# A change to a kernel

A Trainium2 kernel in Tile. Each change is traced through the code before it is run; then its result is given, and at the end why.

## The inputs

From the reference program:

~~~python
D_MODEL = 1024
BATCH = 1
SEQ = 512
DEPTH = 2
RET_HEADS = 4
RET_QK_W = D_MODEL // 2
RET_V_W = D_MODEL
RET_QK_DIM = RET_QK_W // RET_HEADS
RET_V_DIM = RET_V_W // RET_HEADS
RET_CHUNK = 128
ROPE_BASE = 10000.0
SB_HEADS = 8
SB_W = D_MODEL // 2
SB_HEAD_DIM = SB_W // SB_HEADS
SB_BLOCK = 128
SSM_W = D_MODEL // 2
SSM_GROUP = 16
SSM_GROUPS = SSM_W // SSM_GROUP
SSM_STATE = 64
DT_MIN = 1e-3
DT_MAX = 1e-1
EPS = 1e-6
IN_SIZES = (RET_QK_W, RET_QK_W, RET_V_W, RET_V_W,
            SB_W, SB_W, SB_W, SB_W,
            SSM_W, SSM_W,
            D_MODEL, D_MODEL, D_MODEL)
IN_W = sum(IN_SIZES)
kernel_name = "hybrid_retention_stickbreak_s5_gated"
F32 = jnp.float32
_drawn_inputs = setup_inputs
def setup_inputs(seed: int = 0) -> dict:
    key = jax.random.key(seed)
    ks = jax.random.split(key, 24)
    L = DEPTH
    def nrm(k, shape, std):
        return jax.random.normal(k, shape, F32) * std
    def gain(k, shape):
        return 1.0 + 0.05 * jax.random.normal(k, shape, F32)
    n_idx = jnp.arange(SSM_STATE, dtype=F32)
    a_re = -0.5 + 0.01 * jax.random.normal(ks[8], (L, SSM_GROUPS, SSM_STATE), F32)
    a_im = math.pi * n_idx + 0.01 * jax.random.normal(ks[9], (L, SSM_GROUPS, SSM_STATE), F32)
    log_dt = jax.random.uniform(ks[10], (L, SSM_GROUPS), F32, math.log(DT_MIN), math.log(DT_MAX))
    return {
        "x": jax.random.normal(ks[0], (BATCH, SEQ, D_MODEL), F32),
        "norm_g": gain(ks[1], (L, D_MODEL)),
        "w_in": nrm(ks[2], (L, D_MODEL, IN_W), D_MODEL ** -0.5),
        "ret_q_norm": gain(ks[3], (L, RET_QK_DIM)),
        "ret_k_norm": gain(ks[4], (L, RET_QK_DIM)),
        "ret_out_norm": gain(ks[5], (L, RET_V_W)),
        "sb_q_norm": gain(ks[6], (L, SB_HEAD_DIM)),
        "sb_k_norm": gain(ks[7], (L, SB_HEAD_DIM)),
        "ssm_a_re": a_re,
        "ssm_a_im": a_im,
        "ssm_log_dt": log_dt,
        "ssm_b_re": nrm(ks[11], (L, SSM_GROUPS, SSM_STATE, SSM_GROUP), (2 * SSM_GROUP) ** -0.5),
        "ssm_b_im": nrm(ks[12], (L, SSM_GROUPS, SSM_STATE, SSM_GROUP), (2 * SSM_GROUP) ** -0.5),
        "ssm_c_re": nrm(ks[13], (L, SSM_GROUPS, SSM_GROUP, SSM_STATE), SSM_STATE ** -0.5),
        "ssm_c_im": nrm(ks[14], (L, SSM_GROUPS, SSM_GROUP, SSM_STATE), SSM_STATE ** -0.5),
        "ssm_d": nrm(ks[15], (L, SSM_W), 1.0),
        "ssm_w_glu": nrm(ks[16], (L, SSM_W, SSM_W), SSM_W ** -0.5),
        "ssm_b_glu": nrm(ks[17], (L, SSM_W), 0.01),
        "proj_a": nrm(ks[18], (L, RET_V_W, D_MODEL), RET_V_W ** -0.5),
        "proj_b": nrm(ks[19], (L, SB_W, D_MODEL), SB_W ** -0.5),
        "proj_c": nrm(ks[20], (L, SSM_W, D_MODEL), SSM_W ** -0.5),
        "w_out": nrm(ks[21], (L, D_MODEL, D_MODEL), D_MODEL ** -0.5),
    }
def setup_inputs(seed=0):
    import zlib
    import numpy as np
    out = dict(_drawn_inputs(seed))
    spreads = {}
    factors = {'ret_q_norm': 2.697,
     'sb_q_norm': 8.0,
     'sb_k_norm': 7.893,
     'ssm_a_re': 64.0,
     'ssm_a_im': 34.568,
     'ssm_log_dt': 35.36,
     'ssm_b_re': 49.016,
     'ssm_b_im': 48.352,
     'ssm_c_re': 48.824,
     'ssm_c_im': 49.096,
     'ssm_b_glu': 61.674}
    for name, (base, spread) in spreads.items():
        noise = np.random.default_rng([zlib.crc32(name.encode()), seed]).standard_normal(out[name].shape)
        drawn = base * np.exp(spread * noise) if base else spread * noise
        out[name] = __import__('jax').numpy.asarray(drawn.astype(out[name].dtype))
    for name, factor in factors.items():
        out[name] = (out[name] * factor).astype(out[name].dtype)
    return out
~~~

## The kernel

This version passes the check below. Parts that the changes do not touch are left out, as marked.

~~~python
import math
from contextlib import ExitStack
import numpy as np
import concourse.bass as bass
from concourse import mybir
from concourse._compat import with_exitstack
from concourse.masks import make_identity
F32 = mybir.dt.float32
F32R = mybir.dt.float32r
BF16 = mybir.dt.bfloat16
AF = mybir.ActivationFunctionType
ALU = mybir.AluOpType
PSUM = bass.MemoryType.PSUM
P = 128
L = 2
S = 512
D = 1024
NT = 4
EPS = 1e-6
NU = 98
RET_H = 4
SIZES = dict(rq=512, rk=512, rv=1024, rz=1024, sq=512, sk=512, sv=512, sz=512, cu=512, cz=512, ga=1024, gb=1024, gc=1024)
COL = {}
# ... lines 24 to 27 left out
PAR = {}
NPAR = 0
# ... lines 30 to 33 left out
    PAR[_n] = (NPAR, _s)
    NPAR += _s
CST = {}
NCST = 0
# ... lines 38 to 40 left out
def _tm(w, c0):
    a = w[:, c0 : c0 + 512].reshape(4, 2, P, 512)
    return a.transpose(0, 2, 1, 3).reshape(4, P, 1024)
def _cm(w, c0):
    return w[:, c0 : c0 + 128].reshape(8, P, 128).transpose(1, 0, 2).reshape(1, P, 1024)
def _cm2(w, c0):
    return w[:, c0 : c0 + 256].reshape(4, P, 2, 128).transpose(1, 2, 0, 3).reshape(1, P, 1024)
def _layout(i):
    f = np.float32
    W = np.empty((L, NU, P, 1024), f)
# ... lines 51 to 72 left out
    for l in range(L):
        def put(n, a):
            c, s = PAR[n]
            par[l, :, c : c + s] = a
        def gp(a):
            a = a.reshape((16, P) + a.shape[2:])
            return np.swapaxes(a, 0, 1).reshape(P, -1)
# ... lines 80 to 84 left out
        put("skg", np.tile(i["sb_k_norm"][l], 2)[:, None])
# ... lines 86 to 94 left out
        put("dsk", np.tile(i["ssm_d"][l].reshape(16, 32).T, (4, 1)))
# ... lines 96 to 99 left out
    def put(n, a):
        o, s = CST[n]
        c[:, o : o + s] = np.asarray(a, f).reshape(P, s)
# ... lines 103 to 119 left out
def trunk(ctx: ExitStack, tc, x_in, w_in, par_in, bc_in, ng_in, cst_in, out):
    nc = tc.nc
    TT, TS, STT = nc.vector.tensor_tensor, nc.vector.tensor_scalar, nc.vector.scalar_tensor_tensor
    GT, GS = nc.gpsimd.tensor_tensor, nc.gpsimd.tensor_scalar
    ACT = nc.scalar.activation
    MM = nc.tensor.matmul
    const = ctx.enter_context(tc.tile_pool(name="const", bufs=1))
    wp = ctx.enter_context(tc.tile_pool(name="wp", bufs=5))
    bp = ctx.enter_context(tc.tile_pool(name="bp", bufs=48))
    sp = ctx.enter_context(tc.tile_pool(name="sp", bufs=8))
    dp = ctx.enter_context(tc.tile_pool(name="dp", bufs=1, space=bass.MemoryType.DRAM))
    ps_mm = ctx.enter_context(tc.tile_pool(name="ps_mm", bufs=3, space=PSUM))
    ps_sm = ctx.enter_context(tc.tile_pool(name="ps_sm", bufs=5, space=PSUM))
    def bt(name, dt=F32, shape=(P, 512)):
        return bp.tile(list(shape), dt, tag="b", name=name)
    def st(name, n):
        return sp.tile([P, n], F32, tag="s", name=name, padded_shape=[P, 32])
    def pmm():
        return ps_mm.tile([P, 512], F32, tag="mm", name="mm")
    def psm(name):
        return ps_sm.tile([P, 512], F32, tag="sm", name=name)
    cst = const.tile([P, NCST], F32, name="cst")
    ident = const.tile([P, P], F32, name="ident")
    identb = const.tile([P, P], BF16, name="identb")
    negm = const.tile([P, P], BF16, name="negm")
    mhalf = const.tile([P, 32], F32, name="mhalf")
    zero1 = const.tile([P, 1], F32, name="zero1")
    hh = const.tile([P, 8, S], F32R, name="hh")
    hl = const.tile([P, 8, S], F32R, name="hl")
    x1 = dp.tile([S, D], F32, name="x1")
    def C(n):
        o, s = CST[n]
        return cst[:, o : o + s]
# ... lines 153 to 160 left out
    def rsqrt_mean(out_, ssum, n, eps, cols):
        t = st("ms", cols)
        with tc.high_priority():
            GS(out=t, in0=ssum, scalar1=1.0 / n, scalar2=eps, op0=ALU.mult, op1=ALU.add)
            GT(out=out_, in0=t, in1=mhalf[:, :cols], op=ALU.pow)
    def split(src, name, shape):
        h = bt(name + "h", F32R, shape)
        l = bt(name + "l", F32R, shape)
        ACT(h, src, AF.Copy)
        TT(out=l, in0=src, in1=h.bitcast(F32), op=ALU.subtract)
        return h, l
    def weights(l):
        for u in range(NU):
            raw = wp.tile([P, 1024], F32, tag="raw", name="raw", bufs=2)
            nc.sync.dma_start(out=raw, in_=w_in[l, u])
            wh = wp.tile([P, 1024], F32R, tag="wh", name="wh")
            wl = wp.tile([P, 1024], F32R, tag="wl", name="wl")
            ACT(wh, raw, AF.Copy)
            TT(out=wl, in0=raw, in1=wh.bitcast(F32), op=ALU.subtract)
            yield wh, wl
    def three(ps, a, b, first, last):
        MM(ps, a[0], b[0], start=first, stop=False)
        MM(ps, a[0], b[1], start=False, stop=False)
        MM(ps, a[1], b[0], start=False, stop=last)
    def hblock(k, t):
        return hh[:, k, t * P : t * P + P], hl[:, k, t * P : t * P + P]
    def hstride(k, t):
        return hh[:, k, t : S : 4], hl[:, k, t : S : 4]
    def channel_major(w, rhs, nk, off=0):
        ps = pmm()
        for k in range(nk):
            sl = slice(off + 128 * k, off + 128 * k + 128)
            three(ps, (w[0][:, sl], w[1][:, sl]), rhs(k), k == 0, k == nk - 1)
        return ps
    def hrhs(k):
        return hh[:, k, :], hl[:, k, :]
    def normalise(t, xh, gB):
        xn = [bt("xn0"), bt("xn1")]
        ss, rs = st("ss", 2), st("rs", 1)
        for c in range(2):
            STT(out=xn[c], in0=xh[c], scalar=1.0, in1=xh[c], op0=ALU.mult, op1=ALU.mult, accum_out=ss[:, c : c + 1])
        GT(out=ss[:, 0:1], in0=ss[:, 0:1], in1=ss[:, 1:2], op=ALU.add)
        rsqrt_mean(rs, ss[:, 0:1], D, EPS, 1)
        for g in range(2):
            STT(out=xn[g], in0=xh[g], scalar=rs, in1=gB[g], op0=ALU.mult, op1=ALU.mult)
            pt = psm("xT")
            for q in range(4):
                nc.tensor.transpose(pt[:, q * P : q * P + P], xn[g][:, q * P : q * P + P], ident)
            p3 = pt.rearrange("p (q t) -> p q t", q=4)
            dh = hh[:, 4 * g : 4 * g + 4, t * P : t * P + P]
            dl = hl[:, 4 * g : 4 * g + 4, t * P : t * P + P]
            ACT(dh, p3, AF.Copy)
            TT(out=dl, in0=p3, in1=dh.bitcast(F32), op=ALU.subtract)
    def load_gain(l):
        gB = [bt("gB0"), bt("gB1")]
        for c in range(2):
            nc.scalar.dma_start(out=gB[c], in_=ng_in[l, 512 * c : 512 * c + 512].partition_broadcast(P))
        return gB
# ... lines 219 to 224 left out
    nc.scalar.dma_start(out=cst, in_=cst_in)
    pars = []
    for l in range(L):
        pl = const.tile([P, NPAR], F32, name=f"par{l}")
        nc.scalar.dma_start(out=pl, in_=par_in[l])
        pars.append(pl)
    NS = L * 16
    kt = {}
    def kc(n, cols=NS):
        kt[n] = const.tile([P, cols], F32, name=n)
        return kt[n]
    def small(n):
        return st(n, NS)
    def lay(ap):
        return ap.rearrange("p (l g) -> p l g", l=L)
    are, aim, dt_ = kc("are"), kc("aim"), kc("dt")
    for l in range(L):
        for n, dst in (("are", are), ("aim", aim), ("ldt", dt_)):
            o, s = PAR[n]
            nc.gpsimd.tensor_copy(out=dst[:, 16 * l : 16 * l + 16], in_=pars[l][:, o : o + s])
    mag, th, kk = kc("mag"), kc("th"), kc("kk")
    ACT(dt_, dt_, AF.Exp)
    TT(out=mag, in0=dt_, in1=are, op=ALU.mult)
    ACT(mag, mag, AF.Exp)
    TT(out=th, in0=dt_, in1=aim, op=ALU.mult)
    MAGIC = float(1.5 * 2**23)
    two_pi = 2 * math.pi
    C1 = 6.28125
    C2 = float(np.round((two_pi - C1) * 2**20) / 2**20)
    C3 = float(np.float32(two_pi - C1 - C2))
    TS(out=kk, in0=th, scalar1=1.0 / two_pi, scalar2=MAGIC, op0=ALU.mult, op1=ALU.add)
    TS(out=kk, in0=kk, scalar1=MAGIC, scalar2=None, op0=ALU.subtract)
    for c in (C1, C2, C3):
        STT(out=th, in0=kk, scalar=-c, in1=th, op0=ALU.mult, op1=ALU.add)
    sh, ch, ah = kc("sh"), kc("ch"), kc("ah")
    TS(out=th, in0=th, scalar1=0.5, scalar2=math.pi / 2, op0=ALU.mult, op1=ALU.min)
    TS(out=th, in0=th, scalar1=-math.pi / 2, scalar2=None, op0=ALU.max)
    STT(out=ah, in0=th, scalar=-1.0, in1=th, op0=ALU.mult, op1=ALU.max)
    TS(out=ah, in0=ah, scalar1=-1.0, scalar2=math.pi / 2, op0=ALU.mult, op1=ALU.add)
    ACT(sh, th, AF.Sin)
    ACT(ch, ah, AF.Sin)
    cs, sn = kc("cs"), kc("sn")
    STT(out=sn, in0=sh, scalar=2.0, in1=ch, op0=ALU.mult, op1=ALU.mult)
    STT(out=cs, in0=sh, scalar=-2.0, in1=sh, op0=ALU.mult, op1=ALU.mult)
    TS(out=cs, in0=cs, scalar1=1.0, scalar2=None, op0=ALU.add)
    def cmul(o_re, o_im, a_re, a_im, b_re, b_im, tmp, eng=None):
        e = TT if eng is None else eng
        t1, t2, t3 = tmp
        e(out=t1, in0=a_re, in1=b_re, op=ALU.mult)
        e(out=t2, in0=a_im, in1=b_im, op=ALU.mult)
        e(out=t3, in0=a_re, in1=b_im, op=ALU.mult)
        e(out=o_re, in0=t1, in1=t2, op=ALU.subtract)
        e(out=t1, in0=a_im, in1=b_re, op=ALU.mult)
        e(out=o_im, in0=t3, in1=t1, op=ALU.add)
    def cm(o, a, b):
        cmul(o[0], o[1], a[0], a[1], b[0], b[1], (small("m1"), small("m2"), small("m3")))
    pw_re, pw_im = kc("pw_re", NS * 5), kc("pw_im", NS * 5)
    pw = [pw_re.rearrange("p (g e) -> p g e", e=5), pw_im.rearrange("p (g e) -> p g e", e=5)]
    def pwr(e):
        return pw[0][:, :, e], pw[1][:, :, e]
    nc.gpsimd.memset(pw[0][:, :, 0], 1.0)
    nc.gpsimd.memset(pw[1][:, :, 0], 0.0)
    TT(out=pwr(1)[0], in0=mag, in1=cs, op=ALU.mult)
    TT(out=pwr(1)[1], in0=mag, in1=sn, op=ALU.mult)
    den, nr, co_re, co_im = kc("den"), kc("nr"), kc("co_re"), kc("co_im")
    t1, t2 = small("t1"), small("t2")
    TT(out=t1, in0=are, in1=are, op=ALU.mult)
    TT(out=t2, in0=aim, in1=aim, op=ALU.mult)
    TT(out=den, in0=t1, in1=t2, op=ALU.add)
    nc.vector.reciprocal(out=den, in_=den)
    TS(out=nr, in0=pwr(1)[0], scalar1=-1.0, scalar2=None, op0=ALU.add)
    t1, t2 = small("t1"), small("t2")
    TT(out=t1, in0=nr, in1=are, op=ALU.mult)
    TT(out=t2, in0=pwr(1)[1], in1=aim, op=ALU.mult)
    TT(out=t1, in0=t1, in1=t2, op=ALU.add)
    TT(out=co_re, in0=t1, in1=den, op=ALU.mult)
    t1, t2 = small("t1"), small("t2")
    TT(out=t1, in0=pwr(1)[1], in1=are, op=ALU.mult)
    TT(out=t2, in0=nr, in1=aim, op=ALU.mult)
    TT(out=t1, in0=t1, in1=t2, op=ALU.subtract)
    TT(out=co_im, in0=t1, in1=den, op=ALU.mult)
    for e, (a, b) in {2: (1, 1), 3: (2, 1), 4: (2, 2)}.items():
        cm(pwr(e), pwr(a), pwr(b))
    r4 = kc("r4")
    TT(out=r4, in0=mag, in1=mag, op=ALU.mult)
    TT(out=r4, in0=r4, in1=r4, op=ALU.mult)
    u2, u4 = (kc("u2r"), kc("u2i")), (kc("u4r"), kc("u4i"))
    cm(u2, (cs, sn), (cs, sn))
    cm(u4, u2, u2)
    fine = [kc("fr", NS * 8).rearrange("p (g b) -> p g b", b=8), kc("fi", NS * 8).rearrange("p (g b) -> p g b", b=8)]
    coar = [kc("cr", NS * 16).rearrange("p (g b) -> p g b", b=16), kc("ci", NS * 16).rearrange("p (g b) -> p g b", b=16)]
    dbl = [bt(f"dbl{i}")[:, : NS * 8] for i in range(3)]
    def doubling(tab, n0, n, step):
        s = n0
        while s < n:
            m = min(s, n - s)
            tmp = [d[:, : NS * m].rearrange("p (g b) -> p g b", b=m) for d in dbl]
            sr, si = step(s)
            cmul(
                tab[0][:, :, s : s + m], tab[1][:, :, s : s + m], tab[0][:, :, 0:m], tab[1][:, :, 0:m],
                sr.to_broadcast([P, NS, m]), si.to_broadcast([P, NS, m]), tmp,
            )
            s += m
    for i in range(2):
        nc.vector.tensor_copy(out=fine[i][:, :, 0:1], in_=u4[i].unsqueeze(2))
    doubling(fine, 1, 8, lambda s: (fine[0][:, :, s - 1 : s], fine[1][:, :, s - 1 : s]))
    nc.gpsimd.memset(coar[0][:, :, 0:1], 1.0)
    nc.gpsimd.memset(coar[1][:, :, 0:1], 0.0)
    for i in range(2):
        nc.vector.tensor_copy(out=coar[i][:, :, 1:2], in_=fine[i][:, :, 7:8])
    s = 2
    while s < 16:
        h = s // 2
        tmp = [d[:, :NS].rearrange("p (g b) -> p g b", b=1) for d in dbl]
        q = [coar[i][:, :, h : h + 1] for i in range(2)]
        cmul(coar[0][:, :, s : s + 1], coar[1][:, :, s : s + 1], q[0], q[1], q[0], q[1], tmp)
        m = s - 1
        tmp = [d[:, : NS * m].rearrange("p (g b) -> p g b", b=m) for d in dbl]
        cmul(
            coar[0][:, :, s + 1 : s + 1 + m], coar[1][:, :, s + 1 : s + 1 + m],
            coar[0][:, :, 1 : 1 + m], coar[1][:, :, 1 : 1 + m],
            coar[0][:, :, s : s + 1].to_broadcast([P, NS, m]), coar[1][:, :, s : s + 1].to_broadcast([P, NS, m]), tmp,
        )
        s *= 2
    pn = []
    for i in range(2):
        t = kc(f"pn{i}", NS * 5)
        GS(out=t, in0=kt["pw_re" if i == 0 else "pw_im"], scalar1=-1.0, scalar2=1.0, op0=ALU.mult, op1=ALU.mult)
        pn.append(t.rearrange("p (g e) -> p g e", e=5))
    def v3(ap, n=32):
        return ap.rearrange("p (g m) -> p g m", m=n)
    def v4(ap):
        return ap.rearrange("p (g j m) -> p g j m", g=4, j=4)
    def PRL(l, n):
        o, s = PAR[n]
        return pars[l][:, o : o + s]
    class Coef:
        def __init__(self, l):
            self.l = l
            self.q = [None] * 4
            self.gen = self.emit()
            self.ready = -1
        def upto(self, q):
            while self.ready < q:
                next(self.gen)
        def step(self):
            next(self.gen, None)
        def emit(self):
            l = self.l
            bri, cri = bt("bri"), bt("cri")
            nc.scalar.dma_start(out=bri, in_=bc_in[l, 0])
            nc.scalar.dma_start(out=cri, in_=bc_in[l, 1])
            bbt, tbt = bt("bb"), [bt("tb0"), bt("tb1")]
            def g16(ap):
                return ap.rearrange("p (g m) -> p g m", m=16)
            def half(ap, h):
                return ap.rearrange("p (g h m) -> p g h m", h=2, m=16)[:, :, h, :]
            def col(n):
                return kt[n][:, 16 * l : 16 * l + 16].unsqueeze(2).to_broadcast([P, 16, 16])
            bb = [g16(bbt[:, 0:256]), g16(bbt[:, 256:512])]
            tb = [g16(tbt[0][:, 0:256]), g16(tbt[0][:, 256:512]), g16(tbt[1][:, 0:256])]
            cmul(bb[0], bb[1], g16(bri[:, 0:256]), g16(bri[:, 256:512]), col("co_re"), col("co_im"), tb, GT)
            yield
            gpm = C("gpm")
            bbx, cx = [bt("bbxr"), bt("bbxi")], [bt("cxr"), bt("cxi")]
            for h in range(2):
                for dst, src in (
                    (bbx[0], bb[0]), (bbx[1], bb[1]), (cx[0], g16(cri[:, 0:256])), (cx[1], g16(cri[:, 256:512])),
                ):
                    GS(out=half(dst, h), in0=src, scalar1=gpm[:, h : h + 1], scalar2=1.0, op0=ALU.mult, op1=ALU.mult)
            yield
            for q in range(4):
                yield from self.quarter(q, bbx, cx)
        def quarter(self, q, bbx, cx):
            l = self.l
            p0 = 16 * l + 4 * q
            def power(tab, rev):
                a = tab[:, p0 : p0 + 4, :]
                a = a[:, :, 0:4][:, :, ::-1] if rev else a[:, :, 1:5]
                return a.unsqueeze(3).to_broadcast([P, 4, 4, 32])
            def mat(ap):
                return v3(ap)[:, 4 * q : 4 * q + 4, :].unsqueeze(2).to_broadcast([P, 4, 4, 32])
            def sub(ap):
                return v3(ap)[:, 4 * q : 4 * q + 4, :]
            ab = [bt("abr"), bt("abi")]
            tm = [bt(f"ct{i}") for i in range(3)]
            cmul(
                v4(ab[0]), v4(ab[1]), mat(bbx[0]), mat(bbx[1]), power(pw[0], True), power(pw[1], True),
                [v4(x) for x in tm], GT,
            )
            yield
            win = []
            for i in range(2):
                pt = psm("winT")
                for p in range(4):
                    nc.tensor.transpose(pt[:, p * P : p * P + P], ab[i][:, p * P : p * P + P], ident)
                w = bt(f"win{i}")
                ACT(w, pt, AF.Copy)
                win.append(w)
            ca = [sp.tile([P, 4, 5, 32], F32, tag="ca", name=f"ca{i}", bufs=4) for i in range(2)]
            tm = [bt(f"ct{i}") for i in range(2)]
            nc.gpsimd.tensor_copy(out=ca[0][:, :, 0, :], in_=sub(cx[0]))
            GS(out=ca[1][:, :, 0, :], in0=sub(cx[1]), scalar1=-1.0, scalar2=1.0, op0=ALU.mult, op1=ALU.mult)
            GT(out=v4(tm[0]), in0=mat(cx[0]), in1=power(pw[0], False), op=ALU.mult)
            GT(out=v4(tm[1]), in0=mat(cx[1]), in1=power(pn[1], False), op=ALU.mult)
            GT(out=ca[0][:, :, 1:5, :], in0=v4(tm[0]), in1=v4(tm[1]), op=ALU.add)
            yield
            tm = [bt(f"ct{i}") for i in range(2)]
            GT(out=v4(tm[0]), in0=mat(cx[1]), in1=power(pn[0], False), op=ALU.mult)
            GT(out=v4(tm[1]), in0=mat(cx[0]), in1=power(pn[1], False), op=ALU.mult)
            GT(out=ca[1][:, :, 1:5, :], in0=v4(tm[0]), in1=v4(tm[1]), op=ALU.add)
            ddg = sp.tile([P, 4, 32], F32, tag="ddg", name="ddg", bufs=2)
            GT(
                out=ddg, in0=C("irep").unsqueeze(1).to_broadcast([P, 4, 32]),
                in1=PRL(l, "dsk")[:, 4 * q : 4 * q + 4].unsqueeze(2).to_broadcast([P, 4, 32]), op=ALU.mult,
            )
            mt = bt("mt")
            nc.gpsimd.memset(mt, 0.0)
            yield
            pk = psm("pk")
            for p in range(4):
                r = slice(32 * p, 32 * p + 32)
                c = slice(128 * q + 32 * p, 128 * q + 32 * p + 32)
                for i in range(2):
                    MM(
                        pk[r, 0:P], bbx[i][:, c], ca[i][:, p, 0:4, :].rearrange("p a b -> p (a b)"),
                        start=i == 0, stop=False,
                    )
                MM(pk[r, 0:32], ident[:, 0:32], ddg[:, p, :], start=False, stop=True)
            for i in range(4):
                for p in range(4):
                    dst = mt[32 * i : 32 * i + 32, p * P + 32 * i : p * P + P]
                    src = pk[32 * p : 32 * p + 32, 0 : P - 32 * i]
                    if p % 2:
                        ACT(dst, src, AF.Copy)
                    else:
                        nc.vector.tensor_copy(out=dst, in_=src)
            yield
            T = [bt("Tr"), bt("Ti")]
            tm = [bt(f"ct{i}") for i in range(3)]
            def v816(ap):
                return ap.rearrange("p (g a b) -> p g a b", g=4, a=16)
            def A(i):
                return coar[i][:, p0 : p0 + 4, :].unsqueeze(3).to_broadcast([P, 4, 16, 8])
            def B(i):
                return fine[i][:, p0 : p0 + 4, :].unsqueeze(2).to_broadcast([P, 4, 16, 8])
            cmul(v816(T[0]), v816(T[1]), A(0), A(1), B(0), B(1), [v816(x) for x in tm], GT)
            self.q[q] = win, ca, mt, T
            self.ready = q
            yield
    coefs = [Coef(l) for l in range(L)]
    def weave(mains, sides, n=1):
        for m in mains:
            m()
            for _ in range(n):
                while sides:
                    try:
                        next(sides[0])
                        break
                    except StopIteration:
                        sides.pop(0)
    def drain(sides):
        while sides:
            for _ in sides.pop(0):
                pass
    def layer(l, last):
        def PR(n):
            return PRL(l, n)
        coef = coefs[l]
        ws = weights(l)
        def token_major(lhs, evac):
            units = []
            def piece(t):
                if not units:
                    units.extend(next(ws) for _ in range(4))
                ps = pmm()
                for k in range(8):
                    w = units[k // 2]
                    sl = slice(512 * (k % 2), 512 * (k % 2) + 512)
                    three(ps, lhs(k, t), (w[0][:, sl], w[1][:, sl]), k == 0, k == 7)
                evac(t, ps)
            return [lambda t=t: piece(t) for t in range(NT)]
        sq = [[bt(f"sq{t}{h}") for h in range(2)] for t in range(NT)]
        sk = [bt(f"sk{i}") for i in range(4)]
        sv = [bt(f"sv{t}") for t in range(NT)]
        def sb_norm(ps):
            s2 = bt("sq2")
            ACT(s2, ps, AF.Square)
            ss, rs = st("sbss", 8), st("sbrs", 8)
            nc.vector.tensor_reduce(out=ss, in_=v3(s2, 64), axis=mybir.AxisListType.X, op=ALU.add)
            rsqrt_mean(rs, ss, 64, EPS, 8)
            qn = bt("sbn")
            TT(out=v3(qn, 64), in0=v3(ps, 64), in1=rs.unsqueeze(2).to_broadcast([P, 8, 64]), op=ALU.mult)
            pt = psm("sbT")
            for i in range(4):
                nc.tensor.transpose(pt[:, i * P : i * P + P], qn[:, i * P : i * P + P], ident)
            return pt
        def sq_evac(t, ps):
            pt = sb_norm(ps)
            for h in range(2):
                TS(out=sq[t][h], in0=pt, scalar1=PR("sqg")[:, h : h + 1], scalar2=0.125, op0=ALU.mult, op1=ALU.mult)
        def sk_evac(t, ps):
            pt = sb_norm(ps)
            for i in range(4):
                ACT(sk[i][:, t * P : t * P + P], pt[:, i * P : i * P + P], AF.Copy, scale=PR("skg"))
        U = [bt(f"U{q}") for q in range(4)]
        def cu_evac(j, ps):
            for q in range(4):
                ACT(
                    U[q].rearrange("p (g j m) -> p g j m", g=4, j=4)[:, :, j, :],
                    ps[:, q * P : q * P + P].rearrange("p (g m) -> p g m", g=4), AF.Copy,
                )
        g = [None] * 4
        def ssm(q):
# ... lines 539 to 562 left out
            G = [bt("Gr"), bt("Gi")]
# ... lines 564 to 569 left out
            H = [bt("Hr"), bt("Hi")]
            for i in range(2):
                nc.gpsimd.memset(v3(H[i], P)[:, :, 0:1], 0.0)
            def sh0(ap):
                return v3(ap, P)[:, :, 0:127]
            def sh1(ap):
                return v3(ap, P)[:, :, 1:128]
# ... lines 577 to 585 left out
            ysb = bt("ysb")
            ACT(ysb.rearrange("p (j g m) -> p g j m", j=4, g=4), v4(py), AF.Copy)
            yield
            pt = psm("yT")
            for j in range(4):
                nc.tensor.transpose(pt[:, j * P : j * P + P], ysb[:, j * P : j * P + P], ident)
            y = bt("y")
            ACT(y.rearrange("p (c j) -> p j c", j=4), pt.rearrange("p (j c) -> p j c", j=4), AF.Copy)
            u, sg = bt("gu"), bt("gs")
            ACT(u, y, AF.Square, scale=math.sqrt(0.044715))
            STT(out=u, in0=u, scalar=1.0, in1=y, op0=ALU.add, op1=ALU.mult)
            ACT(sg, u, AF.Sigmoid, scale=2.0 * math.sqrt(2.0 / math.pi))
            TT(out=y, in0=y, in1=sg, op=ALU.mult)
            g[q] = y
            yield
        def silu(name, dst):
            def piece(m):
                ps = channel_major(next(ws), hrhs, 8)
                sg = bt(name)
                ACT(sg, ps, AF.Sigmoid)
                TT(out=sg, in0=ps, in1=sg, op=ALU.mult)
                dst[m] = sg
            return [lambda m=m: piece(m) for m in range(len(dst))]
        acc = [None] * 8
        def merge(ys, nk, first, done=None):
            sigs = {}
            unit = []
            def gate(m):
                ps = channel_major(next(ws), hrhs, 8)
                sigs[m] = bt("gate")
                ACT(sigs[m], ps, AF.Sigmoid)
            def proj(m):
                if nk == 8:
                    ps = channel_major(next(ws), lambda k: ys[k], 8)
                else:
                    if m % 2 == 0:
                        unit[:] = [next(ws)]
                    ps = channel_major(unit[0], lambda k: ys[k], 4, 512 * (m % 2))
                sg = sigs.pop(m)
                TT(out=sg, in0=ps, in1=sg, op=ALU.mult)
                if first:
                    acc[m] = sg
                else:
                    TT(out=acc[m], in0=acc[m], in1=sg, op=ALU.add)
                if done is not None:
                    done[m] = split(acc[m], "mg", (P, 512))
            pieces = []
            for m in range(0, 8, 2):
                pieces += [lambda m=m: gate(m), lambda m=m: gate(m + 1), lambda m=m: proj(m), lambda m=m: proj(m + 1)]
            return pieces
# ... lines 636 to 640 left out
            def scores(ps, off, h, b):
                n = 128 * (b + 1)
                MM(ps[:, off : off + n], sq[b][h][:, pair * P : pair * P + P], kT[:, 0:n], start=True, stop=False)
                MM(ps[:, off + n - P : off + n], identb, negm, start=False, stop=True)
            def weights_of(ps, segs):
                kp, sg = bt("kp"), bt("sg")
                ACT(kp, ps, AF.Sigmoid, scale=-1.0)
                ACT(sg, ps, AF.Sigmoid)
                for off, n in segs:
                    v = kp[:, off + 1 : off + n][:, ::-1]
                    nc.vector.tensor_tensor_scan(v, v, zero1.to_broadcast([P, n - 1]), 1.0, ALU.mult, ALU.add)
                TT(out=sg[:, 0:511], in0=sg[:, 0:511], in1=kp[:, 1:512], op=ALU.mult)
                return sg
            def wblk(h, b, kb):
                if b == 0:
                    return w02[h][:, kb * P : kb * P + P]
                if b == 1:
                    return w1[:, 256 * h + kb * P : 256 * h + kb * P + P]
                if b == 2:
                    return w02[h][:, 128 + kb * P : 128 + kb * P + P]
                return w3[h][:, kb * P : kb * P + P]
# ... lines 662 to 740 left out
        def rv_evac(c):
            def evac(t, ps):
                rv[t][c] = bt("rv")
                ACT(rv[t][c], ps, AF.Copy)
            return evac
        state = [None, None]
        def ret_chunk(n):
# ... lines 748 to 754 left out
            for c in range(2):
# ... lines 756 to 780 left out
                TT(out=v3(ytok[n][c], 256), in0=v3(po, 256), in1=rs.unsqueeze(2).to_broadcast([P, 2, 256]), op=ALU.mult)
                yield
        ya = [None] * 8
        def rz(m):
            ps = channel_major(next(ws), hrhs, 8)
            sg = bt("rz")
            ACT(sg, ps, AF.Sigmoid)
            STT(out=sg, in0=ps, scalar=PR("rog")[:, m : m + 1], in1=sg, op0=ALU.mult, op1=ALU.mult)
            pt = psm("yaT")
            for t in range(NT):
                nc.tensor.transpose(
                    pt[:, t * P : t * P + P], ytok[t][m // 4][:, (m % 4) * P : (m % 4) * P + P], ident
                )
            TT(out=sg, in0=pt, in1=sg, op=ALU.mult)
            ya[m] = split(sg, "ya", (P, 512))
        def coef_steps(c):
            while c.ready < 3:
                c.step()
                yield
        side_c = [coef_steps(coef)]
        weave(token_major(hblock, sq_evac) + token_major(hstride, cu_evac), side_c)
        ssms = [ssm(q) for q in range(4)]
        weave(token_major(hblock, sk_evac) + token_major(hblock, lambda t, ps: ACT(sv[t], ps, AF.Copy)), ssms, 2)
        zc, zb = [None] * 4, [None] * 4
        weave(silu("cz", zc) + silu("sz", zb), ssms, 2)
        drain(ssms)
        sbs = [sb_pair(i) for i in range(4)]
        weave([], sbs)
        gs = [None] * 4
        yc = [None] * 4
        glu_w = []
        def glu(m):
# ... lines 813 to 815 left out
            if m % 2 == 0:
                glu_w[:] = [next(ws)]
            ps = channel_major(glu_w[0], lambda k: gs[k], 4, 512 * (m % 2))
            sg = bt("glu")
            ACT(sg, ps, AF.Sigmoid, bias=PR("bglu")[:, m : m + 1])
# ... lines 821 to 823 left out
        weave([lambda m=m: glu(m) for m in range(4)], sbs)
# ... lines 825 to 831 left out
        def yb_split():
            for m in range(4):
                TT(out=sbo[m], in0=sbo[m], in1=zb[m], op=ALU.mult)
                yb[m] = split(sbo[m], "yb", (P, 512))
                yield
        rets = [yb_split()]
        weave(token_major(hblock, rv_evac(0)) + token_major(hblock, rv_evac(1)), rets)
        drain(rets)
        rets = [ret_chunk(n) for n in range(NT)]
        weave(merge(yb, 4, False), rets)
        drain(rets)
        weave([lambda m=m: rz(m) for m in range(8)], [])
        mg = [None] * 8
        mains = merge(ya, 8, False, mg)
        weave(mains[:12], [])
        if not last:
            coefs[l + 1].upto(0)
        weave(mains[12:], [])
        gB = None if last else load_gain(l + 1)
        src = x_in if l == 0 else x1
        dst = out if last else x1
        xh = [[None] * 2 for _ in range(NT)]
        for c in range(2):
# ... lines 855 to 858 left out
            def res_evac(t, ps, c=c, cc=cc):
                TT(out=xh[t][c], in0=ps, in1=xh[t][c], op=ALU.add)
                nc.scalar.dma_start(out=dst[t * P : t * P + P, cc], in_=xh[t][c])
                if c == 1 and not last:
                    normalise(t, xh[t], gB)
            weave(token_major(lambda k, t: tuple(m[:, t * P : t * P + P] for m in mg[k]), res_evac), [])
    coefs[0].upto(0)
    for l in range(L):
        layer(l, l == L - 1)
_INS = ["x", "w", "par", "bc", "ng", "cst"]
def kernel(**inputs):
    import concourse.bacc as _bacc
    import concourse.tile as _tile
    from concourse.bass_utils import run_bass_kernel_spmd as _run
    ins = _layout({k: np.asarray(v) for k, v in inputs.items()})
    nc = _bacc.Bacc("TRN2", target_bir_lowering=False, num_devices=1)
    arrays, args = {}, []
    for name in _INS:
        a = np.ascontiguousarray(ins[name])
        arrays[f"in_{name}"] = a
        args.append(nc.dram_tensor(f"in_{name}", a.shape, mybir.dt.from_np(a.dtype), kind="ExternalInput").ap())
    args.append(nc.dram_tensor("out_0", (S, D), F32, kind="ExternalOutput").ap())
    with _tile.TileContext(nc) as tc:
        trunk(tc, *args)
    r = _run(nc, [arrays], core_ids=[0])
    return r.results[0]["out_0"].reshape(1, S, D)
~~~

## The check

Each version is built for the chip and then run in the instruction-level simulator with its race detector on. The run must end, and the outputs must be finite and agree with the reference within bounds. A version can fail by a data race, a semaphore race, a deadlock, NaN or inf, wrong values, a read of memory that it has not written, or a refusal by the build. The simulator fills memory that was never written with NaN and refuses most reads of bytes that still belong to an earlier tile. Tile gives a tile its slot at its first write; tiles of one tag take their slots in the order in which the code first writes them, while other ready work may be reordered; a deadlock over slots is found when the kernel is built. The race detector takes semaphore waits and drains, with what follows from them, as order. Queue order serves between TensorE's matmuls and transposes, except in the row-tile case below; on another engine it does not order a compute instruction's write after an earlier compute instruction's read, whatever the distance. It also counts as data races, when nothing orders them, two engines on one PSUM bank and 32-partition quadrant, reads included; two matmuls from different row tiles of one tiling mode into one bank and quadrant; and two Pool instructions in which different Q7 cores both read or both write the same 16 partitions, the cores being counted from each operand's start partition. A wait on an engine's compute instruction covers its earlier compute instructions. Most reads of SBUF or PSUM bytes last written under another tensor's name are refused, padding included.

## Change 1, to the kernel above

~~~diff
--- before.py
+++ after.py
@@ -238,35 +238,12 @@
     def lay(ap):
         return ap.rearrange("p (l g) -> p l g", l=L)
     are, aim, dt_ = kc("are"), kc("aim"), kc("dt")
-    for l in range(L):
-        for n, dst in (("are", are), ("aim", aim), ("ldt", dt_)):
-            o, s = PAR[n]
-            nc.gpsimd.tensor_copy(out=dst[:, 16 * l : 16 * l + 16], in_=pars[l][:, o : o + s])
-    mag, th, kk = kc("mag"), kc("th"), kc("kk")
-    ACT(dt_, dt_, AF.Exp)
-    TT(out=mag, in0=dt_, in1=are, op=ALU.mult)
-    ACT(mag, mag, AF.Exp)
-    TT(out=th, in0=dt_, in1=aim, op=ALU.mult)
-    MAGIC = float(1.5 * 2**23)
-    two_pi = 2 * math.pi
-    C1 = 6.28125
-    C2 = float(np.round((two_pi - C1) * 2**20) / 2**20)
-    C3 = float(np.float32(two_pi - C1 - C2))
-    TS(out=kk, in0=th, scalar1=1.0 / two_pi, scalar2=MAGIC, op0=ALU.mult, op1=ALU.add)
-    TS(out=kk, in0=kk, scalar1=MAGIC, scalar2=None, op0=ALU.subtract)
-    for c in (C1, C2, C3):
-        STT(out=th, in0=kk, scalar=-c, in1=th, op0=ALU.mult, op1=ALU.add)
-    sh, ch, ah = kc("sh"), kc("ch"), kc("ah")
-    TS(out=th, in0=th, scalar1=0.5, scalar2=math.pi / 2, op0=ALU.mult, op1=ALU.min)
-    TS(out=th, in0=th, scalar1=-math.pi / 2, scalar2=None, op0=ALU.max)
-    STT(out=ah, in0=th, scalar=-1.0, in1=th, op0=ALU.mult, op1=ALU.max)
-    TS(out=ah, in0=ah, scalar1=-1.0, scalar2=math.pi / 2, op0=ALU.mult, op1=ALU.add)
-    ACT(sh, th, AF.Sin)
-    ACT(ch, ah, AF.Sin)
-    cs, sn = kc("cs"), kc("sn")
-    STT(out=sn, in0=sh, scalar=2.0, in1=ch, op0=ALU.mult, op1=ALU.mult)
-    STT(out=cs, in0=sh, scalar=-2.0, in1=sh, op0=ALU.mult, op1=ALU.mult)
-    TS(out=cs, in0=cs, scalar1=1.0, scalar2=None, op0=ALU.add)
+    r4 = kc("r4")
+    co_re, co_im = kc("co_re"), kc("co_im")
+    pw = [kc(n, NS * 5).rearrange("p (g e) -> p g e", e=5) for n in ("pw_re", "pw_im")]
+    pn = [kc(n, NS * 5).rearrange("p (g e) -> p g e", e=5) for n in ("pn_re", "pn_im")]
+    fine = [kc(n, NS * 8).rearrange("p (g b) -> p g b", b=8) for n in ("fr", "fi")]
+    coar = [kc(n, NS * 16).rearrange("p (g b) -> p g b", b=16) for n in ("cr", "ci")]
     def cmul(o_re, o_im, a_re, a_im, b_re, b_im, tmp, eng=None):
         e = TT if eng is None else eng
         t1, t2, t3 = tmp
@@ -276,81 +253,115 @@
         e(out=o_re, in0=t1, in1=t2, op=ALU.subtract)
         e(out=t1, in0=a_im, in1=b_re, op=ALU.mult)
         e(out=o_im, in0=t3, in1=t1, op=ALU.add)
-    def cm(o, a, b):
-        cmul(o[0], o[1], a[0], a[1], b[0], b[1], (small("m1"), small("m2"), small("m3")))
-    pw_re, pw_im = kc("pw_re", NS * 5), kc("pw_im", NS * 5)
-    pw = [pw_re.rearrange("p (g e) -> p g e", e=5), pw_im.rearrange("p (g e) -> p g e", e=5)]
-    def pwr(e):
-        return pw[0][:, :, e], pw[1][:, :, e]
-    nc.gpsimd.memset(pw[0][:, :, 0], 1.0)
-    nc.gpsimd.memset(pw[1][:, :, 0], 0.0)
-    TT(out=pwr(1)[0], in0=mag, in1=cs, op=ALU.mult)
-    TT(out=pwr(1)[1], in0=mag, in1=sn, op=ALU.mult)
-    den, nr, co_re, co_im = kc("den"), kc("nr"), kc("co_re"), kc("co_im")
-    t1, t2 = small("t1"), small("t2")
-    TT(out=t1, in0=are, in1=are, op=ALU.mult)
-    TT(out=t2, in0=aim, in1=aim, op=ALU.mult)
-    TT(out=den, in0=t1, in1=t2, op=ALU.add)
-    nc.vector.reciprocal(out=den, in_=den)
-    TS(out=nr, in0=pwr(1)[0], scalar1=-1.0, scalar2=None, op0=ALU.add)
-    t1, t2 = small("t1"), small("t2")
-    TT(out=t1, in0=nr, in1=are, op=ALU.mult)
-    TT(out=t2, in0=pwr(1)[1], in1=aim, op=ALU.mult)
-    TT(out=t1, in0=t1, in1=t2, op=ALU.add)
-    TT(out=co_re, in0=t1, in1=den, op=ALU.mult)
-    t1, t2 = small("t1"), small("t2")
-    TT(out=t1, in0=pwr(1)[1], in1=are, op=ALU.mult)
-    TT(out=t2, in0=nr, in1=aim, op=ALU.mult)
-    TT(out=t1, in0=t1, in1=t2, op=ALU.subtract)
-    TT(out=co_im, in0=t1, in1=den, op=ALU.mult)
-    for e, (a, b) in {2: (1, 1), 3: (2, 1), 4: (2, 2)}.items():
-        cm(pwr(e), pwr(a), pwr(b))
-    r4 = kc("r4")
-    TT(out=r4, in0=mag, in1=mag, op=ALU.mult)
-    TT(out=r4, in0=r4, in1=r4, op=ALU.mult)
-    u2, u4 = (kc("u2r"), kc("u2i")), (kc("u4r"), kc("u4i"))
-    cm(u2, (cs, sn), (cs, sn))
-    cm(u4, u2, u2)
-    fine = [kc("fr", NS * 8).rearrange("p (g b) -> p g b", b=8), kc("fi", NS * 8).rearrange("p (g b) -> p g b", b=8)]
-    coar = [kc("cr", NS * 16).rearrange("p (g b) -> p g b", b=16), kc("ci", NS * 16).rearrange("p (g b) -> p g b", b=16)]
-    dbl = [bt(f"dbl{i}")[:, : NS * 8] for i in range(3)]
-    def doubling(tab, n0, n, step):
-        s = n0
-        while s < n:
-            m = min(s, n - s)
+    def tables():
+        for l in range(L):
+            for n, dst in (("are", are), ("aim", aim), ("ldt", dt_)):
+                o, s = PAR[n]
+                nc.gpsimd.tensor_copy(out=dst[:, 16 * l : 16 * l + 16], in_=pars[l][:, o : o + s])
+        mag, th, kk = kc("mag"), kc("th"), kc("kk")
+        ACT(dt_, dt_, AF.Exp)
+        TT(out=mag, in0=dt_, in1=are, op=ALU.mult)
+        ACT(mag, mag, AF.Exp)
+        TT(out=th, in0=dt_, in1=aim, op=ALU.mult)
+        MAGIC = float(1.5 * 2**23)
+        two_pi = 2 * math.pi
+        C1 = 6.28125
+        C2 = float(np.round((two_pi - C1) * 2**20) / 2**20)
+        C3 = float(np.float32(two_pi - C1 - C2))
+        yield
+        TS(out=kk, in0=th, scalar1=1.0 / two_pi, scalar2=MAGIC, op0=ALU.mult, op1=ALU.add)
+        TS(out=kk, in0=kk, scalar1=MAGIC, scalar2=None, op0=ALU.subtract)
+        for c in (C1, C2, C3):
+            STT(out=th, in0=kk, scalar=-c, in1=th, op0=ALU.mult, op1=ALU.add)
+        yield
+        sh, ch, ah = kc("sh"), kc("ch"), kc("ah")
+        TS(out=th, in0=th, scalar1=0.5, scalar2=math.pi / 2, op0=ALU.mult, op1=ALU.min)
+        TS(out=th, in0=th, scalar1=-math.pi / 2, scalar2=None, op0=ALU.max)
+        STT(out=ah, in0=th, scalar=-1.0, in1=th, op0=ALU.mult, op1=ALU.max)
+        TS(out=ah, in0=ah, scalar1=-1.0, scalar2=math.pi / 2, op0=ALU.mult, op1=ALU.add)
+        ACT(sh, th, AF.Sin)
+        ACT(ch, ah, AF.Sin)
+        yield
+        cs, sn = kc("cs"), kc("sn")
+        STT(out=sn, in0=sh, scalar=2.0, in1=ch, op0=ALU.mult, op1=ALU.mult)
+        STT(out=cs, in0=sh, scalar=-2.0, in1=sh, op0=ALU.mult, op1=ALU.mult)
+        TS(out=cs, in0=cs, scalar1=1.0, scalar2=None, op0=ALU.add)
+        def cm(o, a, b):
+            cmul(o[0], o[1], a[0], a[1], b[0], b[1], (small("m1"), small("m2"), small("m3")))
+        def pwr(e):
+            return pw[0][:, :, e], pw[1][:, :, e]
+        nc.gpsimd.memset(pw[0][:, :, 0], 1.0)
+        nc.gpsimd.memset(pw[1][:, :, 0], 0.0)
+        TT(out=pwr(1)[0], in0=mag, in1=cs, op=ALU.mult)
+        TT(out=pwr(1)[1], in0=mag, in1=sn, op=ALU.mult)
+        yield
+        den, nr = kc("den"), kc("nr")
+        t1, t2 = small("t1"), small("t2")
+        TT(out=t1, in0=are, in1=are, op=ALU.mult)
+        TT(out=t2, in0=aim, in1=aim, op=ALU.mult)
+        TT(out=den, in0=t1, in1=t2, op=ALU.add)
+        nc.vector.reciprocal(out=den, in_=den)
+        yield
+        TS(out=nr, in0=pwr(1)[0], scalar1=-1.0, scalar2=None, op0=ALU.add)
+        t1, t2 = small("t1"), small("t2")
+        TT(out=t1, in0=nr, in1=are, op=ALU.mult)
+        TT(out=t2, in0=pwr(1)[1], in1=aim, op=ALU.mult)
+        TT(out=t1, in0=t1, in1=t2, op=ALU.add)
+        TT(out=co_re, in0=t1, in1=den, op=ALU.mult)
+        t1, t2 = small("t1"), small("t2")
+        TT(out=t1, in0=pwr(1)[1], in1=are, op=ALU.mult)
+        TT(out=t2, in0=nr, in1=aim, op=ALU.mult)
+        TT(out=t1, in0=t1, in1=t2, op=ALU.subtract)
+        TT(out=co_im, in0=t1, in1=den, op=ALU.mult)
+        for e, (a, b) in {2: (1, 1), 3: (2, 1), 4: (2, 2)}.items():
+            cm(pwr(e), pwr(a), pwr(b))
+            yield
+        TT(out=r4, in0=mag, in1=mag, op=ALU.mult)
+        TT(out=r4, in0=r4, in1=r4, op=ALU.mult)
+        u2, u4 = (kc("u2r"), kc("u2i")), (kc("u4r"), kc("u4i"))
+        cm(u2, (cs, sn), (cs, sn))
+        yield
+        cm(u4, u2, u2)
+        yield
+        dbl = [bt(f"dbl{i}")[:, : NS * 8] for i in range(3)]
+        def doubling(tab, n0, n, step):
+            s = n0
+            while s < n:
+                m = min(s, n - s)
+                tmp = [d[:, : NS * m].rearrange("p (g b) -> p g b", b=m) for d in dbl]
+                sr, si = step(s)
+                cmul(
+                    tab[0][:, :, s : s + m], tab[1][:, :, s : s + m], tab[0][:, :, 0:m], tab[1][:, :, 0:m],
+                    sr.to_broadcast([P, NS, m]), si.to_broadcast([P, NS, m]), tmp,
+                )
+                s += m
+                yield
+        for i in range(2):
+            nc.vector.tensor_copy(out=fine[i][:, :, 0:1], in_=u4[i].unsqueeze(2))
+        yield from doubling(fine, 1, 8, lambda s: (fine[0][:, :, s - 1 : s], fine[1][:, :, s - 1 : s]))
+        nc.gpsimd.memset(coar[0][:, :, 0:1], 1.0)
+        nc.gpsimd.memset(coar[1][:, :, 0:1], 0.0)
+        for i in range(2):
+            nc.vector.tensor_copy(out=coar[i][:, :, 1:2], in_=fine[i][:, :, 7:8])
+        s = 2
+        while s < 16:
+            h = s // 2
+            tmp = [d[:, :NS].rearrange("p (g b) -> p g b", b=1) for d in dbl]
+            q = [coar[i][:, :, h : h + 1] for i in range(2)]
+            cmul(coar[0][:, :, s : s + 1], coar[1][:, :, s : s + 1], q[0], q[1], q[0], q[1], tmp)
+            yield
+            m = s - 1
             tmp = [d[:, : NS * m].rearrange("p (g b) -> p g b", b=m) for d in dbl]
-            sr, si = step(s)
             cmul(
-                tab[0][:, :, s : s + m], tab[1][:, :, s : s + m], tab[0][:, :, 0:m], tab[1][:, :, 0:m],
-                sr.to_broadcast([P, NS, m]), si.to_broadcast([P, NS, m]), tmp,
+                coar[0][:, :, s + 1 : s + 1 + m], coar[1][:, :, s + 1 : s + 1 + m],
+                coar[0][:, :, 1 : 1 + m], coar[1][:, :, 1 : 1 + m],
+                coar[0][:, :, s : s + 1].to_broadcast([P, NS, m]), coar[1][:, :, s : s + 1].to_broadcast([P, NS, m]), tmp,
             )
-            s += m
-    for i in range(2):
-        nc.vector.tensor_copy(out=fine[i][:, :, 0:1], in_=u4[i].unsqueeze(2))
-    doubling(fine, 1, 8, lambda s: (fine[0][:, :, s - 1 : s], fine[1][:, :, s - 1 : s]))
-    nc.gpsimd.memset(coar[0][:, :, 0:1], 1.0)
-    nc.gpsimd.memset(coar[1][:, :, 0:1], 0.0)
-    for i in range(2):
-        nc.vector.tensor_copy(out=coar[i][:, :, 1:2], in_=fine[i][:, :, 7:8])
-    s = 2
-    while s < 16:
-        h = s // 2
-        tmp = [d[:, :NS].rearrange("p (g b) -> p g b", b=1) for d in dbl]
-        q = [coar[i][:, :, h : h + 1] for i in range(2)]
-        cmul(coar[0][:, :, s : s + 1], coar[1][:, :, s : s + 1], q[0], q[1], q[0], q[1], tmp)
-        m = s - 1
-        tmp = [d[:, : NS * m].rearrange("p (g b) -> p g b", b=m) for d in dbl]
-        cmul(
-            coar[0][:, :, s + 1 : s + 1 + m], coar[1][:, :, s + 1 : s + 1 + m],
-            coar[0][:, :, 1 : 1 + m], coar[1][:, :, 1 : 1 + m],
-            coar[0][:, :, s : s + 1].to_broadcast([P, NS, m]), coar[1][:, :, s : s + 1].to_broadcast([P, NS, m]), tmp,
-        )
-        s *= 2
-    pn = []
-    for i in range(2):
-        t = kc(f"pn{i}", NS * 5)
-        GS(out=t, in0=kt["pw_re" if i == 0 else "pw_im"], scalar1=-1.0, scalar2=1.0, op0=ALU.mult, op1=ALU.mult)
-        pn.append(t.rearrange("p (g e) -> p g e", e=5))
+            s *= 2
+            yield
+        for i in range(2):
+            GS(out=pn[i], in0=pw[i], scalar1=-1.0, scalar2=1.0, op0=ALU.mult, op1=ALU.mult)
+        yield
     def v3(ap, n=32):
         return ap.rearrange("p (g m) -> p g m", m=n)
     def v4(ap):
@@ -358,6 +369,14 @@
     def PRL(l, n):
         o, s = PAR[n]
         return pars[l][:, o : o + s]
+    def cmul_steps(o_re, o_im, a_re, a_im, b_re, b_im, tmp):
+        t1, t2, t3 = tmp
+        for o, a, b, op in (
+            (t1, a_re, b_re, ALU.mult), (t2, a_im, b_im, ALU.mult), (t3, a_re, b_im, ALU.mult),
+            (o_re, t1, t2, ALU.subtract), (t1, a_im, b_re, ALU.mult), (o_im, t3, t1, ALU.add),
+        ):
+            GT(out=o, in0=a, in1=b, op=op)
+            yield
     class Coef:
         def __init__(self, l):
             self.l = l
@@ -383,8 +402,7 @@
                 return kt[n][:, 16 * l : 16 * l + 16].unsqueeze(2).to_broadcast([P, 16, 16])
             bb = [g16(bbt[:, 0:256]), g16(bbt[:, 256:512])]
             tb = [g16(tbt[0][:, 0:256]), g16(tbt[0][:, 256:512]), g16(tbt[1][:, 0:256])]
-            cmul(bb[0], bb[1], g16(bri[:, 0:256]), g16(bri[:, 256:512]), col("co_re"), col("co_im"), tb, GT)
-            yield
+            yield from cmul_steps(bb[0], bb[1], g16(bri[:, 0:256]), g16(bri[:, 256:512]), col("co_re"), col("co_im"), tb)
             gpm = C("gpm")
             bbx, cx = [bt("bbxr"), bt("bbxi")], [bt("cxr"), bt("cxi")]
             for h in range(2):
@@ -408,11 +426,10 @@
                 return v3(ap)[:, 4 * q : 4 * q + 4, :]
             ab = [bt("abr"), bt("abi")]
             tm = [bt(f"ct{i}") for i in range(3)]
-            cmul(
+            yield from cmul_steps(
                 v4(ab[0]), v4(ab[1]), mat(bbx[0]), mat(bbx[1]), power(pw[0], True), power(pw[1], True),
-                [v4(x) for x in tm], GT,
+                [v4(x) for x in tm],
             )
-            yield
             win = []
             for i in range(2):
                 pt = psm("winT")
@@ -422,17 +439,17 @@
                 ACT(w, pt, AF.Copy)
                 win.append(w)
             ca = [sp.tile([P, 4, 5, 32], F32, tag="ca", name=f"ca{i}", bufs=4) for i in range(2)]
-            tm = [bt(f"ct{i}") for i in range(2)]
             nc.gpsimd.tensor_copy(out=ca[0][:, :, 0, :], in_=sub(cx[0]))
             GS(out=ca[1][:, :, 0, :], in0=sub(cx[1]), scalar1=-1.0, scalar2=1.0, op0=ALU.mult, op1=ALU.mult)
-            GT(out=v4(tm[0]), in0=mat(cx[0]), in1=power(pw[0], False), op=ALU.mult)
-            GT(out=v4(tm[1]), in0=mat(cx[1]), in1=power(pn[1], False), op=ALU.mult)
-            GT(out=ca[0][:, :, 1:5, :], in0=v4(tm[0]), in1=v4(tm[1]), op=ALU.add)
-            yield
-            tm = [bt(f"ct{i}") for i in range(2)]
-            GT(out=v4(tm[0]), in0=mat(cx[1]), in1=power(pn[0], False), op=ALU.mult)
-            GT(out=v4(tm[1]), in0=mat(cx[0]), in1=power(pn[1], False), op=ALU.mult)
-            GT(out=ca[1][:, :, 1:5, :], in0=v4(tm[0]), in1=v4(tm[1]), op=ALU.add)
+            yield
+            for i in range(2):
+                tm = [bt(f"ct{i}") for i in range(2)]
+                GT(out=v4(tm[0]), in0=mat(cx[i]), in1=power((pw, pn)[i][0], False), op=ALU.mult)
+                yield
+                GT(out=v4(tm[1]), in0=mat(cx[1 - i]), in1=power(pn[1], False), op=ALU.mult)
+                yield
+                GT(out=ca[i][:, :, 1:5, :], in0=v4(tm[0]), in1=v4(tm[1]), op=ALU.add)
+                yield
             ddg = sp.tile([P, 4, 32], F32, tag="ddg", name="ddg", bufs=2)
             GT(
                 out=ddg, in0=C("irep").unsqueeze(1).to_broadcast([P, 4, 32]),
@@ -468,7 +485,7 @@
                 return coar[i][:, p0 : p0 + 4, :].unsqueeze(3).to_broadcast([P, 4, 16, 8])
             def B(i):
                 return fine[i][:, p0 : p0 + 4, :].unsqueeze(2).to_broadcast([P, 4, 16, 8])
-            cmul(v816(T[0]), v816(T[1]), A(0), A(1), B(0), B(1), [v816(x) for x in tm], GT)
+            yield from cmul_steps(v816(T[0]), v816(T[1]), A(0), A(1), B(0), B(1), [v816(x) for x in tm])
             self.q[q] = win, ca, mt, T
             self.ready = q
             yield
@@ -483,6 +500,17 @@
                         break
                     except StopIteration:
                         sides.pop(0)
+    def weave_some(sides, n, allowed=None):
+        total = 4
+        for _ in range(n):
+            while sides:
+                if total - len(sides) > allowed():
+                    return
+                try:
+                    next(sides[0])
+                    break
+                except StopIteration:
+                    sides.pop(0)
     def drain(sides):
         while sides:
             for _ in sides.pop(0):
@@ -793,16 +821,23 @@
                 )
             TT(out=sg, in0=pt, in1=sg, op=ALU.mult)
             ya[m] = split(sg, "ya", (P, 512))
-        def coef_steps(c):
-            while c.ready < 3:
+        def coef_steps(c, q=3):
+            while c.ready < q:
                 c.step()
                 yield
         side_c = [coef_steps(coef)]
-        weave(token_major(hblock, sq_evac) + token_major(hstride, cu_evac), side_c)
+        if l == 0:
+            side_c.insert(0, tables())
+        weave(token_major(hblock, sq_evac) + token_major(hstride, cu_evac), side_c, 4)
         ssms = [ssm(q) for q in range(4)]
-        weave(token_major(hblock, sk_evac) + token_major(hblock, lambda t, ps: ACT(sv[t], ps, AF.Copy)), ssms, 2)
         zc, zb = [None] * 4, [None] * 4
-        weave(silu("cz", zc) + silu("sz", zb), ssms, 2)
+        for piece in (
+            token_major(hblock, sk_evac) + token_major(hblock, lambda t, ps: ACT(sv[t], ps, AF.Copy))
+            + silu("cz", zc) + silu("sz", zb)
+        ):
+            weave([piece], side_c, 5)
+            weave_some(ssms, 2, lambda: coef.ready)
+        drain(side_c)
         drain(ssms)
         sbs = [sb_pair(i) for i in range(4)]
         weave([], sbs)
@@ -842,11 +877,9 @@
         drain(rets)
         weave([lambda m=m: rz(m) for m in range(8)], [])
         mg = [None] * 8
-        mains = merge(ya, 8, False, mg)
-        weave(mains[:12], [])
-        if not last:
-            coefs[l + 1].upto(0)
-        weave(mains[12:], [])
+        ahead = [] if last else [coef_steps(coefs[l + 1], 0)]
+        weave(merge(ya, 8, False, mg), ahead, 4)
+        drain(ahead)
         gB = None if last else load_gain(l + 1)
         src = x_in if l == 0 else x1
         dst = out if last else x1
@@ -862,7 +895,6 @@
                 if c == 1 and not last:
                     normalise(t, xh[t], gB)
             weave(token_major(lambda k, t: tuple(m[:, t * P : t * P + P] for m in mg[k]), res_evac), [])
-    coefs[0].upto(0)
     for l in range(L):
         layer(l, l == L - 1)
 _INS = ["x", "w", "par", "bc", "ng", "cst"]
@@ -878,7 +910,7 @@
         arrays[f"in_{name}"] = a
         args.append(nc.dram_tensor(f"in_{name}", a.shape, mybir.dt.from_np(a.dtype), kind="ExternalInput").ap())
     args.append(nc.dram_tensor("out_0", (S, D), F32, kind="ExternalOutput").ap())
-    with _tile.TileContext(nc) as tc:
+    with _tile.TileContext(nc) as tc, tc.manual_schedule(engines={mybir.EngineType.Pool}):
         trunk(tc, *args)
     r = _run(nc, [arrays], core_ids=[0])
     return r.results[0]["out_0"].reshape(1, S, D)
~~~

### Trace

1. The diff, hunk by hunk.
 - Setup: `are, aim, dt_, r4, co_re, co_im, pw, pn, fine, coar` are created up front in `const`. The arithmetic moves into a generator `tables()`, and `pn0/pn1` become `pn_re/pn_im`.
 - `cmul_steps`: six Pool operations with a yield after each.
 - `Coef.emit` and `quarter`: the same tiles (tags `b`, `ca`, `ddg`, `sm`), with finer yields.
 - `weave_some`: a gate on `coef.ready`.
 - `layer`: `tables()` is put in front of `side_c` in layer 0. Phase one weaves 4 side steps per piece. The next 16 pieces weave 5 side steps and up to 2 ssm steps. `ahead` replaces `upto(0)`.
 - `coefs[0].upto(0)` is removed.
 - `manual_schedule(engines={Pool})`: Pool keeps the code's order.

2. Are the tables written before they are read? `tables()` yields after MAGIC/C3 (1), kk/th (2), Sin (3), pwr(1) (4), den (5), the three powers (6 to 8), u2 (9), u4 (10), doubling at s=1,2,4 (11 to 13), coar at s=2,4,8 twice each (14 to 19), and pn (20). `weave` works on `sides[0]` only, so every table instruction is traced before the first `Coef` step. `col("co_re")` reads `kt["co_re"]`, which `kc` has registered. This order holds.

3. Is `GS(out=pn[i], in0=pw[i], ...)` legal? Both are [128, 32, 5] fp32 views of whole SBUF tiles. Power e=0 comes from the memsets and e=1..4 from pwr(1) and the `cm` calls. All columns are written, and Pool may read SBUF.

4. Does the rewritten `ca` loop compute the same thing? For i=0: cx[0]*pw[0] + cx[1]*pn[1]. For i=1: cx[1]*pn[0] + cx[0]*pn[1]. Both match the removed lines. The six operations of `cmul_steps` match `cmul` in order and operands.

5. `Coef` steps counted by `next`. Steps 1 to 6 are the bb products and step 7 is bbx/cx. Quarter 0: steps 8 to 13 are ab, 14 is winT plus the first write of both `ca` tiles, 15 to 20 the `ca` products, 21 ddg and mt, 22 pk, 23 to 28 T, and 29 `self.ready = q`. A quarter is 22 steps. The `ca` first writes fall at steps 14, 36, 58 and 80; `ready` rises at 29, 51, 73 and 95.

6. Layer 0. Phase one has 8 pieces of 4 steps, 32 in all: 20 for tables and 12 for `Coef`. After piece k of the next loop the count is 12+5k. `ready` becomes 0 at k=4 (count 32). Step 58 comes at k=10 (57 after k=9), so pieces 4 to 9 give ssm(0) up to 12 steps before quarter 2 writes `ca`. The number of yields in `ssm` is partly left out. Twelve steps look ample, though the printed lines do not prove it. For quarter 3, step 80 is at k=14, and pieces 8 to 13 give ssm(1) another 12.

7. The gate: `total - len(sides) > allowed()`. With four ssms left the index is 0 and is refused while ready is -1. With three left the index is 1 and waits for ready 1. It is tested again after each pop, so no ssm is entered before its quarter.

8. Layer 1. `ahead = [coef_steps(coefs[1], 0)]` runs inside `merge`, 16 pieces of 4 steps, which exceeds 29. It stops once ready is 0, at exactly step 29. Layer 1's phase one then gives 32 more steps: 29+32 = 61. Step 58 is the 29th of these, the first after piece 8. It is traced before the ssm loop starts, so no ssm(q) of layer 1 precedes it.

9. What does step 58 need? `ca = [sp.tile([P, 4, 5, 32], F32, tag="ca", ..., bufs=4) for i in range(2)]`, first written by `nc.gpsimd.tensor_copy(out=ca[0][:, :, 0, :], ...)`. Quarters 0 and 1 of layer 1 (steps 14 and 36) took all four slots. Quarter 2 needs quarter 0's slot. That tile is handed over in `self.q[q] = win, ca, mt, T`, and its later consumer is ssm(0), traced afterwards. The copy therefore waits for a slot that ssm(0) must free.

10. Can ssm(0) run round the waiting copy? The earlier version raises the same question. Its `Coef` steps were 2 plus 5 per quarter. `upto(0)` took 7 and phase one 8 more, reaching step 15, while quarter 2's `ca` write is step 14. It too traced that write before ssm(0). There, however, Pool was free to take other ready work, so the copy could stand aside while ssm(0) ran. Its pk for quarter 2 (step 16) was not yet traced, so no `sm` tile was held up either.

11. Now Pool follows code order. Behind the copy stand the GS and GT of `rsqrt_mean` for layer 1's `sk_evac`, and ssm(0)'s `nc.gpsimd.memset(v3(H[i], P)[:, :, 0:1], 0.0)`. Can ssm(0) read `ca` without them? Its reading lines are left out, but the printed tags decide more. In `sb_norm`, `TT(out=v3(qn, 64), ..., in1=rs...)` needs `rs` from Pool. `qn` is a tag `b` tile, and its first write precedes those of ssm(0)'s G, H and ysb. `pt = psm("sbT")` likewise stands before later `sm` tiles.

12. The PSUM side agrees. Each sk piece's `ps` comes from `pmm()` with bufs=3 and is held until the `qn` TT has read it. The fourth sk piece cannot get an `mm` slot, and the sv and silu pieces follow it.

13. Could `with tc.high_priority()` lift the rsqrt work past the copy? Under a manual order for Pool, a priority has no choice to act on. Even if it did, the H memset carries no such priority and remains behind the copy, as does any further Pool work of ssm(0). The Trainium skill does not say how the two combine.

14. The cycle: Pool's copy to quarter 2's `ca[0]` waits for release of quarter 0's `ca[0]`; that release waits for ssm(0)'s reads; ssm(0) waits for `b` tiles after `qn` and for H; these wait for Pool instructions behind the copy.

15. Remaining places. In layer 0 `dbl` takes three of 48 `b` slots and is released after the coar loop. Quarter 0's `winT` uses two of five `sm` slots, evacuated by `ACT(w, pt, AF.Copy)`. pk keeps its row slices and its start flag at i == 0. None of these alters an operand rule. Moving the pieces adds no unsynchronised access, since Tile derives dependencies from accesses.

16. Weighing. Values and write-before-read hold by steps 2 to 4. Layer 0's pacing looks safe. Layer 1 starts 29 steps ahead and takes 32 more in phase one, before any ssm, which passes step 58 with only four `ca` slots and a Pool order that cannot yield. The forecast is a slot deadlock, found when the kernel is built. The residual doubt is the exact behaviour of the manual schedule.

Verdict before the run: it deadlocks (chance of passing: 8 in 100).

### Result

The version deadlocked.

~~~text
DeadlockException: Deadlock detected!
Tile ca0_6117 (needed by I-6119, InstTensorCopy from kernel.py::442) is waiting for a slot of tag 'ca' of pool 'sp' (bufs=4); all of that tag's slots are held by ca0_4791, ca0_5810, ca1_4792, ca1_5811.
Tile raw_6530 (needed by I-6531, InstDMACopy from kernel.py::175) is waiting for a slot of tag 'raw' (without tag= or offset=, a tile's tag is its name) of pool 'wp' (bufs=2); all of that tag's slots are held by raw_6518, raw_6524.
Tile wh_6520 (needed by I-6522, InstActivation from kernel.py::178) is waiting for a slot of tag 'wh' (without tag= or offset=, a tile's tag is its name) of pool 'wp' (bufs=5); all of that tag's slots are held by wh_6128, wh_6134, wh_6140, wh_6146, wh_6514.
Tile mm_6417 (needed by I-6418, InstMatmult from kernel.py::182) is waiting for a slot of tag 'mm' (without tag= or offset=, a tile's tag is its name) of pool 'ps_mm' (bufs=3); all of that tag's slots are held by mm_6150, mm_6259, mm_6336.
If the tiles on a line above must be live at the same time, raise bufs= for their tag or give some of them another tag.
  line 913, in kernel: with _tile.TileContext(nc) as tc, tc.manual_schedule(engines={mybir.EngineType.Pool}):
~~~

## Trying a fix

Steps 8 to 14 found it: I-6119 is the copy of step 58, `ca0_4791` and `ca1_4792` are quarter 0's, `ca0_5810` and `ca1_5811` quarter 1's; `mm_6417` is step 12's fourth sk piece. Quarter q must follow the end of `ssm(q - 2)`, which sets `g`.

~~~diff
--- before.py
+++ after.py
@@ -824,5 +824,6 @@
         def coef_steps(c, q=3):
             while c.ready < q:
-                c.step()
+                if c.ready < 1 or g[c.ready - 1] is not None:
+                    c.step()
                 yield
         side_c = [coef_steps(coef)]
@@ -838,5 +839,7 @@
             weave([piece], side_c, 5)
             weave_some(ssms, 2, lambda: coef.ready)
-        drain(side_c)
+        while side_c:
+            weave([lambda: None], side_c, 5)
+            weave_some(ssms, 2, lambda: coef.ready)
         drain(ssms)
         sbs = [sb_pair(i) for i in range(4)]
~~~

Layer 1 now stops at step 51 until `g[0]` is set, so quarter 2's `ca` copy is traced after `ssm(0)`; quarter 3 likewise waits for `g[1]`. The tail loop alternates both sides, since draining a held generator alone would never end. Layer 0 keeps its order if an ssm has at most eight steps. The 48 `b` slots and left-out ssm lines remain the risk; a pass is likely. Chance of passing: 83 in 100.

The patched version passed the check.

The run confirms that the gate removes the deadlock; the patched version was not run on a chip. The patch cures the fault. It waits somewhat longer than needed, for the end of `ssm(0)` where its `ca` reads would do, and gives up layer 1's coefficient steps 52 to 66 ahead of `ssm(0)`. Whether layer 0 kept its order rests on left-out yields, as the forecast's "if" allows.

## Why change 1 failed

The rule, which the result bears out, is this: with `manual_schedule`, Pool runs in code order, so a write that waits for a slot must not precede, in the code, Pool work that the slot's release needs. Before the change the same early copy was harmless, because Pool was free to take other ready work while it waited, and because quarter 2's `pk` was not yet traced before `ssm(0)`, so no `sm` tile was held up either.

On a chip. The build stops while the instructions are being ordered, so no program exists and nothing reaches a chip.

The trace in hindsight. The forecast was right. Steps 8 to 12 decided it and hold: the recount gives 22 steps per quarter and step 58 within layer 1's first phase, and the fourth sk piece had no `mm` slot.

The result settles step 13's doubt in effect: `high_priority` did not free the cycle. Step 6 touches left-out lines of `ssm`. The message bears out layer 0's pacing without giving their yield count, since layer 1's tiles hold all four `ca` slots; the pass of the patched version adds nothing here, because its gate holds layer 0's quarters too. Step 6 also counts pieces 8 and 9 for both `ssm(0)` and `ssm(1)`: pieces 4 to 13 give 20 steps in all, so the "another 12" for `ssm(1)` holds only if `ssm(0)` has at most eight. Step 14's link through tag `b` is not shown, since the message lists no tile of that tag. The `H` memset would close the cycle as well if the `ca` reads of `ssm(0)` need `H`, but those lines are left out.

To carry over. When an engine is pinned to code order and a producer generator is run further ahead, count its first writes to each tag before the first consumer is traced. If that count exceeds `bufs`, check whether the consumer needs instructions queued behind the waiting write on the pinned engine.
